# A change to a kernel

A Trainium2 kernel in raw Bass. Each change is traced through the code before it is run; then its result is given, and at the end why.

## The inputs

From the reference program:

~~~python
D_MODEL = 1024
BATCH = 1
SEQ = 512
DEPTH = 2
PLE_DIM = 256
HEAD_DIM = 64
DA_HEADS = 4
DA_V = 2 * HEAD_DIM
DA_QK = DA_HEADS * 2 * HEAD_DIM
DA_WIDTH = DA_HEADS * DA_V
MLA_HEADS = 8
MLA_NOPE = 64
MLA_ROPE = 32
MLA_V = 64
MLA_Q_RANK = 256
MLA_KV_RANK = 128
MLA_WIDTH = MLA_HEADS * MLA_V
SW_HEADS = 8
SW_KV_HEADS = 2
SW_GROUP = SW_HEADS // SW_KV_HEADS
SW_WINDOW = 128
SW_WIDTH = SW_HEADS * HEAD_DIM
N_BRANCHES = 3
REL_BUCKETS = 32
REL_MAX_DIST = 128
BIAS_HEADS = DA_HEADS + SW_HEADS
Q_BLOCK = 128
ROPE_THETA = 10000.0
EPS = 1e-6
NEG = -1e30
IN_SIZES = (DA_QK, DA_QK, DA_WIDTH, DA_WIDTH,
            MLA_Q_RANK, MLA_KV_RANK, MLA_ROPE, MLA_WIDTH,
            SW_HEADS * HEAD_DIM, SW_KV_HEADS * HEAD_DIM, SW_KV_HEADS * HEAD_DIM, SW_WIDTH,
            N_BRANCHES * D_MODEL)
IN_TOTAL = sum(IN_SIZES)
N_A_LAYERS = DEPTH // 2
N_B_LAYERS = DEPTH - N_A_LAYERS
RMS_EPS = 1e-6
RET_HEADS = D_MODEL // 256
RET_QK_DIM = D_MODEL // RET_HEADS
RET_CHUNK = 128
def setup_inputs(seed=0):
    out = dict(first_inputs(seed))
    for name, value in second_inputs(seed + 1).items():
        if name != "x":
            out[name + "_2"] = value
    return out
def setup_inputs(seed=0):
    import zlib
    import numpy as np
    out = dict(_drawn_inputs(seed))
    spreads = {}
    factors = {'mla_q_norm': 3.226,
     'sw_sinks': 3.552,
     'ret_gn_gain_2': 4.827,
     'kv_norm_2': 5.278,
     'norm_mix_post_2': 4.051,
     'norm_ffn_pre_2': 3.164,
     'norm_ffn_post_2': 4.727,
     'ffn_conv_b_2': 4.657}
    for name, (base, spread) in spreads.items():
        noise = np.random.default_rng([zlib.crc32(name.encode()), seed]).standard_normal(out[name].shape)
        drawn = base * np.exp(spread * noise) if base else spread * noise
        out[name] = __import__('jax').numpy.asarray(drawn.astype(out[name].dtype))
    for name, factor in factors.items():
        out[name] = (out[name] * factor).astype(out[name].dtype)
    return out
~~~

## The kernel

This version passes the check below. Parts that the changes do not touch are left out, as marked.

~~~python
import math
from contextlib import ExitStack, contextmanager
import numpy as np
import concourse.bass as bass
from concourse import mybir
F32 = mybir.dt.float32
F32R = mybir.dt.float32r
I32 = mybir.dt.int32
ALU = mybir.AluOpType
ACT = mybir.ActivationFunctionType
P = 128
SEQ = 512
QT = SEQ // P
D = 1024
KT = D // P
DEPTH = 2
HEAD = 64
# ... lines 18 to 20 left out
FT = DFF // P
FH = FT // 2
# ... lines 23 to 26 left out
LOWEST = -3.0e38
RING = 2
SLOT = 12
LBANKS = 4
S0, TURN, OUTB = 4, 6, 7
# ... lines 32 to 47 left out
STREAM = []
for _l in range(DEPTH):
# ... lines 50 to 56 stand in the diff
    "hi_done", "lo_done", "chunk_done",
    "dve_step", "act_step",
# ... lines 59 to 64 stand in the diff
    "stage_pe", "stage_act", "stage_dve",
    "stage_loads", "stored", "waits_passed",
)
CREDITS = {"chunk_done": RING, "lo_done": RING, "evicted": LBANKS, "scored": 2, "turned": 4,
# ... lines 69 to 82 left out
    def up(self, name, n=1):
        self.k[name] = self.k.get(name, 0) + n
# ... lines 85 to 87 left out
    def one(self, name):
        return self.add(name, 1)
    def at(self, name, plus=0):
        value = self.base.get(name, 0) + self.k.get(name, 0) + plus
        assert not isinstance(value, int) or value > 0, (name, value)
        return value
    def turns(self, n, body):
        before, c0 = dict(self.k), self.c
        body(0)
        per = {s: v - before.get(s, 0) for s, v in self.k.items()}
# ... lines 98 to 157 left out
def two_stacks_kernel(nc, d, out):
    scratch = nc.dram_tensor("bias_vectors", (2, BHEADS, RV), F32, kind="Internal").ap()
    copies = nc.dram_tensor("bias_copies", (BHEADS, P, RV), F32, kind="Internal").ap()
    with ExitStack() as ctx:
        sems = {n: ctx.enter_context(nc.semaphore(n)) for n in SEMAPHORES}
# ... lines 163 to 166 left out
        HH = sb("h_hi", [P, KT, SEQ], F32R)
        HL = sb("h_lo", [P, KT, SEQ], F32R)
# ... lines 169 to 172 left out
        COLS = sb("columns", [P, 2])
        ID = sb("ident", [P, P])
        ONES = sb("ones", [P, P])
        RSTD = sb("rstd", [P, SEQ])
        RSTD2 = sb("rstd2", [P, SEQ])
        VAR = sb("var", [P, SEQ])
        TA = sb("ta", [P, SEQ])
        TB = sb("tb", [P, SEQ])
        TC = sb("tc", [P, SEQ])
# ... lines 182 to 185 left out
        def at(name, shape, offset, dt=F32):
            size = int(np.prod(shape[1:])) * 4
            assert offset + size <= arena_bytes, (name, offset + size, arena_bytes)
            return nc.alloc_sbuf_tensor_at(name, shape, dt, offset=base + offset)
        T1 = SEQ * 4
        ZH = at("zo_hi", [P, 12, SEQ], 0, F32R)
        ZL = at("zo_lo", [P, 12, SEQ], 12 * T1, F32R)
# ... lines 193 to 219 left out
        BDA = at("bias_da", [P, 4, SEQ], o + 22 * T1)
        BSW = at("bias_sw", [P, 4, SEQ], o + 26 * T1)
# ... lines 222 to 243 left out
        M2 = at("m2", [P, KT, SEQ], 2 * FT * T1)
        SQ2 = at("sq2", [P, KT, SEQ], 0)
# ... lines 246 to 260 stand in the diff
              at("dil_mask2", [P, SEQ], 53 * T1)]
        PERM = at("perm_sb", [P, P], 51 * T1 + T1 // 2)
        DF = RSTD2
        MX, NM, DEN, ES, RC1, SINK, ST, NST, LAMC, SUBG = 0, 8, 16, 24, 32, 40, 48, 50, 56, 58
        def sm(c, n=1):
            return SM[:, c:c + n]
# ... lines 267 to 269 left out
        banks = [ctx.enter_context(nc.psum_tensor(f"bank{b}", [P, SEQ], F32)) for b in range(8)]
        block = ctx.enter_context(nc.Block())
        @block.sync
        def _(sp):
# ... lines 274 to 290 left out
                def pair(i):
                    load(w, width, 2 * i)
                    load(w, width, 2 * i + 1)
# ... lines 294 to 338 left out
        def run(e):
# ... lines 340 to 362 left out
            stage("retout", e.linear, 2, RH, RL, M2)
            stage("post_ret", e.postnorm, M2, SQ2, "mixpost0")
            for l in range(DEPTH):
# ... lines 366 to 372 stand in the diff
                stage(f"down{l}", e.linear, 2, FHI, FLO, M2)
                stage(f"postffn{l}", e.postnorm, M2, SQ2, f"ffnpost{l}")
# ... lines 375 to 381 stand in the diff
        @block.tensor
        def _(pe):
            t = Tally(pe)
            class Programs:
                mine, stage = "stage_pe", 0
# ... lines 387 to 398 left out
                    pe.wait_ge(sems["operand"], t.at("operand"))
# ... lines 400 to 405 left out
                def products(self, bank, tile, width, hi, lo, k, start, stop):
                    slot = t.c % RING
                    w = slice(tile * P, (tile + 1) * P)
                    pe.matmul(banks[bank][:], WH[slot][:, w], hi[:, k, :], start=start, stop=False)
                    pe.matmul(banks[bank][:], WH[slot][:, w], lo[:, k, :], start=False, stop=False)
                    return pe.matmul(banks[bank][:], WL[slot][:, w], hi[:, k, :], start=False, stop=stop)
                def begin(self):
                    t.up("lo_done")
                    pe.wait_ge(sems["lo_done"], t.at("lo_done", CREDITS["lo_done"]))
                def finish(self, ins):
                    ins.then_inc(sems["chunk_done"], t.one("chunk_done"))
                    t.c += 1
                def bank_free(self, of=LBANKS):
                    t.up("evicted")
                    pe.wait_ge(sems["evicted"], t.at("evicted", LBANKS - of))
# ... lines 421 to 426 left out
                def sums(self, bank, n, src, name="squared"):
                    for k in range(n):
                        t.up(name)
                        pe.wait_ge(sems[name], t.at(name))
                        ins = pe.matmul(banks[bank][:], ONES[:], src(k), start=(k == 0), stop=(k == n - 1))
                    ins.then_inc(sems["summed"], t.one("summed"))
                def prenorm(self, targets, sq):
# ... lines 434 to 442 stand in the diff
                        self.whole(j % LBANKS)
                    pe.wait_ge(sems["evicted"], t.at("evicted", LBANKS))
# ... lines 445 to 449 left out
                def attention(self, kind, l):
                    def s_unit(i, m):
                        kb, n = key_blocks(kind, i)
# ... lines 453 to 455 left out
                        pe.wait_ge(sems["scored"], t.at("scored"))
# ... lines 457 to 463 left out
                        ins.then_inc(sems["s_ready"], t.one("s_ready"))
                    def t_unit(u, i):
                        _, n = key_blocks(kind, i)
                        t.up("probs")
                        pe.wait_ge(sems["probs"], t.at("probs"))
                        t.up("pt_copied")
                        pe.wait_ge(sems["pt_copied"], t.at("pt_copied"))
                        for b in range(n):
                            ins = pe.transpose(banks[TURN][:, b * P:(b + 1) * P], SS[u % 4][:, b * P:(b + 1) * P], ID[:])
                        ins.then_inc(sems["turned"], t.one("turned"))
                    def pv_unit(n_unit, i, m):
                        kb, n = key_blocks(kind, i)
                        pe.wait_ge(sems["pt_copied"], t.at("pt_copied", CREDITS["pt_copied"]))
# ... lines 477 to 503 left out
                            pe.wait_ge(sems["evicted"], t.at("evicted", LBANKS - (1 if kind == "da" else 3)))
                            self.turn_v(VF)
                            t.up("v_token")
                            pe.wait_ge(sems["v_token"], t.at("v_token"))
                        pe.wait_ge(sems["evicted"], t.at("evicted", LBANKS))
                        t.up("o_used")
                        pe.wait_ge(sems["o_used"], t.at("o_used"))
# ... lines 511 to 528 left out
                def gates(self, l):
                    def body(it):
                        for j in range(6):
# ... lines 532 to 534 left out
                            for k in range(KT):
                                self.products(g, k, 12, HH, HL, k, k == 0, k == KT - 1)
                            for k in range(4):
# ... lines 538 to 544 stand in the diff
                            for c in range(parts):
# ... lines 546 to 551 stand in the diff
                def ple(self, l):
                    t.up("operand", 10)
                    pe.wait_ge(sems["operand"], t.at("operand"))
# ... lines 555 to 565 left out
                    def body(it):
                        for j in range(2):
                            self.whole(2 * j)
                            self.whole(2 * j + 1)
                    t.turns(FT // 2, body)
                def retention(self):
                    def body(h):
# ... lines 573 to 576 left out
                            pe.wait_ge(sems["evicted"], t.at("evicted", LBANKS))
                            if j:
                                pe.wait_ge(sems["v_token"], t.at("v_token"))
# ... lines 580 to 582 left out
                        pe.wait_ge(sems["rotated"], t.at("rotated"))
# ... lines 584 to 586 left out
                                pe.wait_ge(sems["operand"], t.at("operand"))
# ... lines 588 to 591 left out
                            ins.then_inc(sems["s_ready"], t.one("s_ready"))
                        t.up("operand", 2)
                        pe.wait_ge(sems["operand"], t.at("operand"))
                        pe.wait_ge(sems["v_token"], t.at("v_token"))
# ... lines 596 to 607 left out
                            ins = pe.matmul(banks[S0][:], ONES[:], RY[:, e, :], start=(e == 0), stop=(e == 3))
                        ins.then_inc(sems["small"], t.one("small"))
# ... lines 610 to 681 stand in the diff
        @block.scalar
        def _(act):
            t = Tally(act)
            def hi_part():
# ... lines 686 to 701 left out
            class Programs:
# ... lines 703 to 709 left out
                def setup(self):
                    act.sem_inc(sems["pt_copied"], 1)
# ... lines 712 to 721 left out
                    act.wait_ge(sems["operand"], t.at("operand"))
                    act.dma_start(scratch[0], RVF[:]).then_inc(sems["scratch"], t.add("scratch", 16))
                    act.dma_start(scratch[1], RVW[:]).then_inc(sems["scratch"], t.add("scratch", 16))
# ... lines 725 to 728 left out
                    std()
# ... lines 730 to 739 stand in the diff
                    self.v_out(CV[:])
                    t.up("operand")
                    act.wait_ge(sems["operand"], t.at("operand"))
# ... lines 743 to 745 left out
                def attention(self, kind, l):
                    def e_unit(u, m):
                        _, n = key_blocks(kind, UNITS[u][0])
                        t.up("scored")
                        act.wait_ge(sems["scored"], t.at("scored", CREDITS["scored"]))
                        if kind == "sw":
                            act.activation(sm(ES + u), sm(ST + m), ACT.Exp, bias=sm(NM + u)).then_inc(sems["act_step"], t.one("act_step"))
                        act.activation(SS[u % 4][:, 0:n * P], SS[u % 4][:, 0:n * P], ACT.Exp, bias=sm(NM + u), accum_out=sm(DEN + u)).then_inc(sems["exped"], t.one("exped"))
# ... lines 754 to 756 left out
                        act.wait_ge(sems["turned"], t.at("turned", CREDITS["turned"]))
                        t.up("pv_done")
                        act.wait_ge(sems["pv_done"], t.at("pv_done"))
                        act.copy(PT[n_unit % 2][:, 0:n * P], banks[TURN][:, 0:n * P]).then_inc(sems["pt_copied"], t.one("pt_copied"))
# ... lines 761 to 786 left out
                def gates(self, l):
                    def body(it):
                        for j in range(6):
                            hi_part()
                            t.up("gate_in")
                            act.wait_ge(sems["gate_in"], t.at("gate_in"))
# ... lines 793 to 799 stand in the diff
                    t.turns(4, body)
                def ple(self, l):
                    def body(it):
                        for j in range(2):
                            hi_part()
                            t.up("chunk_done")
                            act.wait_ge(sems["chunk_done"], t.at("chunk_done", CREDITS["chunk_done"]))
                            act.activation((TA, TB)[j][:], banks[2 * j][:], ACT.Sigmoid).then_inc(sems["gate"], t.one("gate"))
# ... lines 808 to 811 left out
                    def body(it):
                        for j in range(2):
                            hi_part()
                            hi_part()
                            t.up("gate_in")
                            act.wait_ge(sems["gate_in"], t.at("gate_in"))
                            act.activation(GL[j][:], CO[j][:], ACT.Gelu_apprx_tanh).then_inc(sems["gate"], t.one("gate"))
# ... lines 819 to 844 left out
                def dilated(self):
                    def e_unit(u):
                        t.up("scored")
                        act.wait_ge(sems["scored"], t.at("scored", CREDITS["scored"]))
                        w = dil_width(UNITS[u][0])
                        act.activation(DP[u % 2][:, 0:w], DP[u % 2][:, 0:w], ACT.Exp, bias=sm(NM + u), accum_out=sm(DEN + u)).then_inc(sems["exped"], t.one("exped"))
                    def c_unit(u):
                        i, m = UNITS[u]
                        for g in range(3):
                            _, n = key_blocks("sw" if g == 0 else "da", i)
                            t.up("turned")
                            act.wait_ge(sems["turned"], t.at("turned", CREDITS["turned"]))
                            if g == 0:
# ... lines 858 to 874 stand in the diff
        @block.vector
        def _(dve):
            t = Tally(dve)
            def lo_part():
                if t.c >= len(WIDTH):
                    return
                slot, n = t.c % RING, WIDTH[t.c] * P
                t.up("hi_done")
                dve.wait_ge(sems["hi_done"], t.at("hi_done"))
                dve.tensor_tensor(WL[slot][:, 0:n], RAW[slot][:, 0:n], WH[slot][:, 0:n].bitcast(F32), ALU.subtract).then_inc(sems["lo_done"], t.one("lo_done"))
                t.c += 1
            def passed():
                dve.sem_inc(sems["waits_passed"], 1)
            def signal(name):
                dve.sem_inc(sems[name], 1)
                t.up(name)
            def chunk():
                t.up("chunk_done")
                dve.wait_ge(sems["chunk_done"], t.at("chunk_done", CREDITS["chunk_done"]))
            def split(hi, lo, src):
                dve.tensor_copy(hi, src).then_inc(sems["dve_step"], t.one("dve_step"))
                dve.wait_ge(sems["dve_step"], t.at("dve_step"))
                dve.tensor_tensor(lo, src, hi.bitcast(F32), ALU.subtract).then_inc(sems["dve_step"], t.one("dve_step"))
                dve.wait_ge(sems["dve_step"], t.at("dve_step"))
# ... lines 899 to 904 left out
                dve.reciprocal(dst[:], VAR[:]).then_inc(sems["dve_step"], t.one("dve_step"))
                dve.wait_ge(sems["dve_step"], t.at("dve_step"))
            class Programs:
# ... lines 908 to 917 left out
                    dve.memset(ONES[:], 1.0).then_inc(sems["dve_step"], t.one("dve_step"))
                    dve.wait_ge(sems["dve_step"], t.at("dve_step"))
# ... lines 920 to 922 left out
                    dve.memset(TAB[BUCKETS:BUCKETS + 1, :], 1.0).then_inc(sems["operand"], t.one("operand"))
                    dve.wait_ge(sems["operand"], t.at("operand"))
                    dve.tensor_copy(ANG[:], POSI[:]).then_inc(sems["dve_step"], t.one("dve_step"))
                    dve.wait_ge(sems["dve_step"], t.at("dve_step"))
                    dve.tensor_scalar(ANG[:], ANG[:], COLS[:, 0:1], None, ALU.mult).then_inc(sems["dve_step"], t.one("dve_step"))
                    dve.wait_ge(sems["dve_step"], t.at("dve_step"))
                    dve.tensor_scalar(TC[:], ANG[:], 1.0 / (2 * math.pi), None, ALU.mult).then_inc(sems["dve_step"], t.one("dve_step"))
                    dve.wait_ge(sems["dve_step"], t.at("dve_step"))
                    dve.tensor_scalar(TC[:], TC[:], MAGIC, None, ALU.add).then_inc(sems["dve_step"], t.one("dve_step"))
                    dve.wait_ge(sems["dve_step"], t.at("dve_step"))
                    dve.tensor_scalar(TC[:], TC[:], -MAGIC, None, ALU.add).then_inc(sems["dve_step"], t.one("dve_step"))
                    dve.wait_ge(sems["dve_step"], t.at("dve_step"))
                    for part in (TWO_PI_A, TWO_PI_B, TWO_PI_C):
                        dve.scalar_tensor_tensor(ANG[:], TC[:], -part, ANG[:], ALU.mult, ALU.add).then_inc(sems["dve_step"], t.one("dve_step"))
                        dve.wait_ge(sems["dve_step"], t.at("dve_step"))
                    dve.tensor_scalar(TB[:], ANG[:], math.pi / 2, None, ALU.add).then_inc(sems["dve_step"], t.one("dve_step"))
                    dve.wait_ge(sems["dve_step"], t.at("dve_step"))
# ... lines 940 to 1063 left out
                    def evict(dst, bank, s=None):
                        if s is None:
                            dve.tensor_tensor(dst, banks[bank][:], RSTD[:], ALU.mult).then_inc(sems["evicted"], t.one("evicted"))
                            dve.wait_ge(sems["evicted"], t.at("evicted", CREDITS["evicted"]))
                        else:
                            dve.scalar_tensor_tensor(dst, banks[bank][:], s, RSTD[:], ALU.mult, ALU.mult).then_inc(sems["evicted"], t.one("evicted"))
                            dve.wait_ge(sems["evicted"], t.at("evicted", CREDITS["evicted"]))
# ... lines 1071 to 1156 left out
                def gates(self, l):
                    def body(it):
                        for j in range(6):
                            b, g, T_ = j % 3, 2 * (j % 2), (TA, TB)[j % 2]
# ... lines 1161 to 1165 left out
                            if b == 0:
                                dve.tensor_tensor(TC[:], T_[:], banks[g + 1][:], ALU.mult).then_inc(sems["evicted"], t.one("evicted"))
                                dve.wait_ge(sems["evicted"], t.at("evicted", CREDITS["evicted"]))
                            else:
                                dve.tensor_tensor(T_[:], T_[:], banks[g + 1][:], ALU.mult).then_inc(sems["evicted"], t.one("evicted"))
                                dve.wait_ge(sems["evicted"], t.at("evicted", CREDITS["evicted"]))
                                dve.tensor_tensor(TC[:], TC[:], T_[:], ALU.add).then_inc(sems["dve_step"], t.one("dve_step"))
                                dve.wait_ge(sems["dve_step"], t.at("dve_step"))
                            if b == 2:
# ... lines 1175 to 1181 stand in the diff
                                lo_part()
                                chunk()
                            n = bass.ds(2 * it + j, 1)
                            dve.tensor_copy(m[:, n, :].rearrange("p o n -> p (o n)"), banks[j][:]).then_inc(sems["evicted"], t.one("evicted"))
                    t.turns(4, body)
                def ple(self, l):
                    for k in range(KT):
                        dve.tensor_copy(HH[:, k, :], X[:, k, :]).then_inc(sems["dve_step"], t.one("dve_step"))
# ... lines 1190 to 1241 left out
                def retention(self):
                    t.up("stage_loads", 48)
                    dve.wait_ge(sems["stage_loads"], t.at("stage_loads"))
                    def body(h):
# ... lines 1246 to 1286 left out
                        for e in range(4):
                            T_ = (TA, TB)[e % 2]
# ... lines 1289 to 1293 left out
                            dve.scalar_tensor_tensor(TC[:], RY[:, e, :], gn, RSTD2[:], ALU.mult, ALU.mult).then_inc(sems["dve_step"], t.one("dve_step"))
# ... lines 1295 to 1297 left out
                            dve.tensor_tensor(TC[:], TC[:], T_[:], ALU.mult).then_inc(sems["dve_step"], t.one("dve_step"))
                            dve.wait_ge(sems["dve_step"], t.at("dve_step"))
                            n = bass.ds(4 * h + e, 1)
                            split(RH[:, n, :].rearrange("p o n -> p (o n)"), RL[:, n, :].rearrange("p o n -> p (o n)"), TC[:])
                    t.turns(RET_HEADS, body)
# ... lines 1303 to 1375 stand in the diff
def tiles(w, columns):
    columns = np.asarray(columns)
# ... lines 1378 to 1385 left out
def chunks(parts, width):
    a = np.concatenate(parts, 1)
    return np.ascontiguousarray(a.reshape(P, -1, width * P).transpose(1, 0, 2))
# ... lines 1389 to 1392 left out
def lay_out(a):
# ... lines 1394 to 1423 left out
    parts = []
# ... lines 1425 to 1429 left out
    kv, q = a["att_w_kv_2"], a["att_w_q_2"][0]
    parts = []
# ... lines 1432 to 1438 stand in the diff
        w[f"up{l}"] = chunks(interleave(plain(up, 0, FT), plain(up, DFF, FT)), 8)
        w[f"down{l}"] = chunks(plain(a["ffn_w_down_2"][l]), FH)
# ... lines 1441 to 1444 left out
    for n in GAINS:
# ... lines 1446 to 1448 left out
        else:
            src = {"pre": "norm_pre", "post": "norm_post", "mixpre": "norm_mix_pre_2", "mixpost": "norm_mix_post_2",
# ... lines 1451 to 1475 left out
~~~

## The check

Each version is built for the chip and then run in the instruction-level simulator with its race detector on. The run must end, and the outputs must be finite and agree with the reference within bounds. A version can fail by a data race, a semaphore race, a deadlock, NaN or inf, wrong values, a read of memory that it has not written, or a refusal by the build. The simulator fills memory that was never written with NaN and refuses most reads of bytes that still belong to an earlier tile.

## Change 1, to the kernel above

~~~diff
--- before.py
+++ after.py
@@ -50,7 +50,7 @@
     STREAM += [(f"lat{_l}", 7, 8), (f"da{_l}", 16, 8), (f"mla{_l}", 8, 8), (f"sw{_l}", 8, 8),
                (f"gate{_l}", 24, 12), (f"wout{_l}", 8, 8), (f"ple{_l}", 8, 10)]
 STREAM += [("ret", 48, 8), ("retout", 16, 8), ("up0", 44, 8), ("down0", 16, FH),
-           ("dil", 48, 12), ("wo", 8, 8), ("up1", 44, 8), ("down1", 16, FH)]
+           ("dil", 72, 8), ("wo", 8, 8), ("up1", 44, 8), ("down1", 16, FH)]
 WIDTH = [w for _, n, w in STREAM for _ in range(n)]
 SEMAPHORES = (
     "loaded", "scratch", "spread", "biased", "raw0", "raw1",
@@ -59,6 +59,7 @@
     "evicted",
     "squared", "summed", "var_ready", "std_ready",
     "operand",
+    "operand_hi",
     "s_ready", "scored", "exped", "probs", "turned", "pt_copied", "pv_done", "o_used",
     "v_turned", "v_token", "z_ready", "gate_in", "gate", "swapped", "rotated", "y_copied", "centred",
     "small",
@@ -246,15 +247,14 @@
         GE = [at(f"conv_in{n}", [P, SEQ + 2], (2 * FT + 2 * n) * T1) for n in range(2)]
         CO = [at(f"conv_out{n}", [P, SEQ], (2 * FT + 4 + n) * T1) for n in range(2)]
         GL = [at(f"gelu{n}", [P, SEQ], (2 * FT + 6 + n) * T1) for n in range(2)]
-        DH = at("dil_hi", [P, KT, SEQ], 0, F32R)
-        DL = at("dil_lo", [P, KT, SEQ], KT * T1, F32R)
-        H2H = at("h2_hi", [P, KT, SEQ], 16 * T1, F32R)
-        H2L = at("h2_lo", [P, KT, SEQ], 24 * T1, F32R)
-        DQ = at("dil_q", [P, 3, SEQ], 32 * T1)
-        DK = at("dil_k", [P, 3, SEQ], 35 * T1)
-        DVT = at("dil_vt", [P, 3, QT, P], 38 * T1)
-        DP = [at(f"dil_p{n}", [P, 10 * P], 41 * T1 + n * 5 * P * 8) for n in range(2)]
-        DPT = [at(f"dil_pt{n}", [P, SEQ], 46 * T1 + n * T1) for n in range(3)]
+        DO = at("dil_out", [P, KT, SEQ], 0)
+        H2H = at("h2_hi", [P, KT, SEQ], 8 * T1, F32R)
+        H2L = at("h2_lo", [P, KT, SEQ], 16 * T1, F32R)
+        DQ = [at(f"dil_q{n}", [P, 3, SEQ], (24 + 9 * n) * T1) for n in range(2)]
+        DK = [at(f"dil_k{n}", [P, 3, SEQ], (27 + 9 * n) * T1) for n in range(2)]
+        DVT = [at(f"dil_vt{n}", [P, 3, QT, P], (30 + 9 * n) * T1) for n in range(2)]
+        DP = [at(f"dil_p{n}", [P, 10 * P], 42 * T1 + n * 5 * P * 8) for n in range(2)]
+        DPT = [at(f"dil_pt{n}", [P, SEQ], 47 * T1 + n * T1) for n in range(2)] + [VAR]
         DC = at("dil_cos", [P, SEQ], 49 * T1)
         DS = at("dil_sin", [P, SEQ], 50 * T1)
         DM = [at("dil_mask0", [P, 2 * P], 51 * T1), at("dil_mask1", [P, SEQ], 52 * T1),
@@ -366,7 +366,7 @@
                 if l == 1:
                     stage("pre_dil", e.prenorm, [(HH, HL, "kv"), (H2H, H2L, "mixpre1")], SQ2)
                     stage("dil", e.dilated)
-                    stage("wo", e.linear, 1, DH, DL, M2)
+                    stage("wo", e.linear, 1, H2H, H2L, M2, DO)
                     stage("post_dil", e.postnorm, M2, SQ2, "mixpost1")
                 stage(f"preffn{l}", e.prenorm, [(HH, HL, f"ffnpre{l}")], SQ2)
                 stage(f"up{l}", e.ffn_up, l)
@@ -375,7 +375,9 @@
         def key_blocks(kind, i):
             n = min(i + 1, 2) if kind == "sw" else i + 1
             return i + 1 - n, n
-        DILS = ((4, 5, 3), (0, 1, 2))
+        DAUX, DSCORES = 2, (3, 4, 5)
+        def dil_bank(par, x):
+            return (par + x) % 2
         def dil_width(i):
             return (key_blocks("sw", i)[1] + 2 * (i + 1)) * P
         UNITS = [(i, m) for i in range(QT) for m in range(2)]
@@ -434,9 +436,9 @@
                     self.sums(OUTB, KT, lambda k: sq[:, k, :])
                 def postnorm(self, m, sq, g):
                     self.sums(OUTB, KT, lambda k: sq[:, k, :])
-                def turn_v(self, src):
+                def turn_v(self, src, bank=TURN):
                     for b in range(QT):
-                        ins = pe.transpose(banks[TURN][:, b * P:(b + 1) * P], src[:, b * P:(b + 1) * P], ID[:])
+                        ins = pe.transpose(banks[bank][:, b * P:(b + 1) * P], src[:, b * P:(b + 1) * P], ID[:])
                     ins.then_inc(sems["v_turned"], t.one("v_turned"))
                 def latents(self, l):
                     for j in range(7):
@@ -538,7 +540,9 @@
                                 ins = self.products(g + 1, KT + k, 12, ZH, ZL, 4 * b + k, k == 0, k == 3)
                             self.finish(ins)
                     t.turns(4, body)
-                def linear(self, parts, hi, lo, m):
+                def linear(self, parts, hi, lo, m, src=None):
+                    if src is not None:
+                        t.up("operand", KT)
                     def body(it):
                         for j in range(2):
                             self.bank_free(2)
@@ -546,6 +550,8 @@
                                 self.begin()
                                 n = WIDTH[t.c]
                                 for k in range(n):
+                                    if src is not None and isinstance(it, int) and it + j == 0:
+                                        pe.wait_ge(sems["operand"], t.at("operand", k + 1 - KT))
                                     ins = self.products(j, k, n, hi, lo, c * n + k, c + k == 0, c == parts - 1 and k == n - 1)
                                 self.finish(ins)
                     t.turns(4, body)
@@ -610,72 +616,93 @@
                         self.sums(S0 + 1, 4, lambda e: RSQ[:, e, :])
                     t.turns(RET_HEADS, body)
                 def dilated(self):
-                    def group(g):
-                        for a in range(3):
-                            hi, lo = (H2H, H2L) if a == 0 else (HH, HL)
-                            self.bank_free(3)
-                            for k in range(KT):
-                                n = a * KT + k
-                                if n % 12 == 0:
-                                    self.begin()
-                                ins = self.products(a, n % 12, 12, hi, lo, k, k == 0, k == KT - 1)
-                                if n % 12 == 11:
-                                    self.finish(ins)
-                        for a in range(2):
+                    def tiles_of(par, x, ks):
+                        hi, lo = (H2H, H2L) if x % 3 == 0 else (HH, HL)
+                        if ks[0] == 0:
+                            self.bank_free(2)
+                            self.begin()
+                        for k in ks:
+                            ins = self.products(dil_bank(par, x), k, 8, hi, lo, k, k == 0, k == KT - 1)
+                        if ks[-1] == KT - 1:
+                            self.finish(ins)
+                    def post(x, begun):
+                        if x % 3 < 2:
                             t.up("operand")
                             pe.wait_ge(sems["operand"], t.at("operand"))
-                            pe.matmul(banks[3][:], PERM[:], (TA if a == 0 else TB)[:], start=True, stop=True).then_inc(sems["swapped"], t.one("swapped"))
+                            if x % 3 == 0:
+                                pe.wait_ge(sems["v_token"], t.at("v_token"))
+                            else:
+                                pe.wait_ge(sems["rotated"], t.at("rotated"))
+                            pe.matmul(banks[DAUX][:], PERM[:], (TA, TB)[x % 3][:], start=True, stop=True).then_inc(sems["swapped"], t.one("swapped"))
                             t.up("rotated")
+                        else:
+                            pe.wait_ge(sems["evicted"], t.at("evicted", LBANKS - begun))
                             pe.wait_ge(sems["rotated"], t.at("rotated"))
-                        pe.wait_ge(sems["evicted"], t.at("evicted", LBANKS))
-                        self.turn_v(DF)
-                        t.up("v_token")
-                        pe.wait_ge(sems["v_token"], t.at("v_token"))
-                    def s_unit(u):
+                            self.turn_v(DF, DAUX)
+                            t.up("v_token")
+                    def s_unit(par, u):
                         i, m = UNITS[u]
                         r = slice(64 * m, 64 * m + 64)
                         t.up("scored")
-                        pe.wait_ge(sems["scored"], t.at("scored"))
+                        pe.wait_ge(sems["scored"], t.at("scored", CREDITS["scored"] - 1))
                         for g in range(3):
                             kb, n = key_blocks("sw" if g == 0 else "da", i)
-                            ins = pe.matmul(banks[DILS[u % 2][g]][:, 0:n * P], DQ[r, g, i * P:(i + 1) * P],
-                                            DK[r, g, kb * P:(kb + n) * P], start=True, stop=True)
+                            ins = pe.matmul(banks[DSCORES[g]][:, 0:n * P], DQ[par][r, g, i * P:(i + 1) * P],
+                                            DK[par][r, g, kb * P:(kb + n) * P], start=True, stop=True)
                         ins.then_inc(sems["s_ready"], t.one("s_ready"))
-                    def t_unit(u):
+                    def t_group(u, g):
                         i, m = UNITS[u]
-                        t.up("probs")
-                        pe.wait_ge(sems["probs"], t.at("probs"))
-                        at_ = 0
-                        for g in range(3):
-                            _, n = key_blocks("sw" if g == 0 else "da", i)
-                            t.up("pt_copied")
-                            pe.wait_ge(sems["pt_copied"], t.at("pt_copied"))
-                            for b in range(n):
-                                ins = pe.transpose(banks[TURN][:, b * P:(b + 1) * P], DP[u % 2][:, at_ + b * P:at_ + (b + 1) * P], ID[:])
-                            ins.then_inc(sems["turned"], t.one("turned"))
-                            at_ += n * P
-                    def pv_unit(u):
+                        at_ = sum(key_blocks("sw" if f == 0 else "da", i)[1] for f in range(g)) * P
+                        t.up("pt_copied")
+                        pe.wait_ge(sems["pt_copied"], t.at("pt_copied"))
+                        for b in range(key_blocks("sw" if g == 0 else "da", i)[1]):
+                            ins = pe.transpose(banks[TURN][:, b * P:(b + 1) * P], DP[u % 2][:, at_ + b * P:at_ + (b + 1) * P], ID[:])
+                        ins.then_inc(sems["turned"], t.one("turned"))
+                    def pv_unit(par, u):
                         i, m = UNITS[u]
                         pe.wait_ge(sems["pt_copied"], t.at("pt_copied", CREDITS["pt_copied"]))
+                        if u == 0:
+                            t.up("o_used")
+                            pe.wait_ge(sems["o_used"], t.at("o_used"))
                         r = slice(64 * m, 64 * m + 64)
                         for g in range(3):
                             kb, n = key_blocks("sw" if g == 0 else "da", i)
                             for b in range(n):
-                                ins = pe.matmul(banks[OUTB][r, i * P:(i + 1) * P], DVT[:, g, kb + b, 64 * m:64 * m + 64],
+                                ins = pe.matmul(banks[OUTB][r, i * P:(i + 1) * P], DVT[par][:, g, kb + b, 64 * m:64 * m + 64],
                                                 DPT[g][:, b * P:(b + 1) * P], start=(g + b == 0), stop=(g == 2 and b == n - 1))
                         ins.then_inc(sems["pv_done"], t.one("pv_done"))
-                    def body(it):
-                        for g in range(3):
-                            group(g)
-                        t.up("o_used")
-                        pe.wait_ge(sems["o_used"], t.at("o_used"))
-                        s_unit(0)
+                    def pair(par, more):
+                        nxt = 1 - par
                         for u in range(len(UNITS)):
                             if u + 1 < len(UNITS):
-                                s_unit(u + 1)
-                            t_unit(u)
-                            pv_unit(u)
-                    t.turns(8, body)
+                                s_unit(par, u + 1)
+                            if u == 0:
+                                if more:
+                                    tiles_of(nxt, 0, range(KT))
+                                post(8, more)
+                            if more:
+                                tiles_of(nxt, u + 1, range(0, 3))
+                                post(u, True)
+                            t.up("probs")
+                            pe.wait_ge(sems["probs"], t.at("probs"))
+                            for g, ks in enumerate((range(3, 5), range(5, 7), range(7, 8))):
+                                t_group(u, g)
+                                if more:
+                                    tiles_of(nxt, u + 1, ks)
+                            pv_unit(par, u)
+                        if more:
+                            pe.wait_ge(sems["rotated"], t.at("rotated"))
+                            s_unit(nxt, 0)
+                    for x in range(9):
+                        tiles_of(0, x, range(KT))
+                        if x < 8:
+                            post(x, False)
+                    pe.wait_ge(sems["rotated"], t.at("rotated"))
+                    s_unit(0, 0)
+                    def body(it):
+                        pair(0, True)
+                        pair(1, not isinstance(it, int) or it < KT // 2 - 1)
+                    t.turns(KT // 2, body)
             e = Programs()
             e.t = t
             run(e)
@@ -730,10 +757,10 @@
                 def postnorm(self, m, sq, g):
                     squares(KT, lambda k: m[:, k, :], lambda k: sq[:, k, :])
                     std()
-                def v_out(self, dst):
+                def v_out(self, dst, bank=TURN):
                     t.up("v_turned")
                     act.wait_ge(sems["v_turned"], t.at("v_turned"))
-                    act.copy(dst, banks[TURN][:].rearrange("p (b k) -> p b k", b=QT)).then_inc(sems["v_token"], t.one("v_token"))
+                    act.copy(dst, banks[bank][:].rearrange("p (b k) -> p b k", b=QT)).then_inc(sems["v_token"], t.one("v_token"))
                 def latents(self, l):
                     for j in range(7):
                         hi_part()
@@ -793,7 +820,10 @@
                             T_ = (TA, TB)[j % 2]
                             act.activation(T_[:], T_[:], ACT.Sigmoid).then_inc(sems["gate"], t.one("gate"))
                     t.turns(4, body)
-                def linear(self, parts, hi, lo, m):
+                def linear(self, parts, hi, lo, m, src=None):
+                    if src is not None:
+                        for k in range(KT):
+                            act.copy(hi[:, k, :], src[:, k, :]).then_inc(sems["operand_hi"], t.one("operand_hi"))
                     def body(it):
                         for j in range(2 * parts):
                             hi_part()
@@ -858,17 +888,31 @@
                                 act.wait_ge(sems["pv_done"], t.at("pv_done", CREDITS["pv_done"]))
                             act.copy(DPT[g][:, 0:n * P], banks[TURN][:, 0:n * P]).then_inc(sems["pt_copied"], t.one("pt_copied"))
                         t.up("pv_done")
-                    def body(it):
-                        for g in range(3):
-                            hi_part()
-                            hi_part()
-                            self.v_out(DVT[:, g])
-                        e_unit(0)
+                    def pair(par, more):
+                        nxt = 1 - par
                         for u in range(len(UNITS)):
+                            if more:
+                                hi_part()
                             if u + 1 < len(UNITS):
                                 e_unit(u + 1)
+                            if u == 0:
+                                self.v_out(DVT[par][:, 2], DAUX)
+                                if more:
+                                    hi_part()
+                            elif more and u % 3 == 2:
+                                self.v_out(DVT[nxt][:, u // 3], DAUX)
                             c_unit(u)
-                    t.turns(8, body)
+                        if more:
+                            e_unit(0)
+                    for x in range(9):
+                        hi_part()
+                        if x % 3 == 2 and x < 8:
+                            self.v_out(DVT[0][:, x // 3], DAUX)
+                    e_unit(0)
+                    def body(it):
+                        pair(0, True)
+                        pair(1, not isinstance(it, int) or it < KT // 2 - 1)
+                    t.turns(KT // 2, body)
             e = Programs()
             e.t = t
             run(e)
@@ -1175,7 +1219,12 @@
                                 n = bass.ds(2 * it + j // 3, 1)
                                 split(YH[:, n, :].rearrange("p o n -> p (o n)"), YL[:, n, :].rearrange("p o n -> p (o n)"), TC[:])
                     t.turns(4, body)
-                def linear(self, parts, hi, lo, m):
+                def linear(self, parts, hi, lo, m, src=None):
+                    if src is not None:
+                        for k in range(KT):
+                            t.up("operand_hi")
+                            dve.wait_ge(sems["operand_hi"], t.at("operand_hi"))
+                            dve.tensor_tensor(lo[:, k, :], src[:, k, :], hi[:, k, :].bitcast(F32), ALU.subtract).then_inc(sems["operand"], t.one("operand"))
                     def body(it):
                         for j in range(2):
                             for c in range(parts):
@@ -1303,73 +1352,88 @@
                 def dilated(self):
                     t.up("stage_loads", 96)
                     dve.wait_ge(sems["stage_loads"], t.at("stage_loads"))
-                    def body(it):
+                    def evict(par, x):
+                        chunk()
+                        g, bank = x // 3, banks[dil_bank(par, x)]
+                        if x % 3 == 0:
+                            dve.scalar_tensor_tensor(TA[:], bank[:], float(HEAD ** -0.5), RSTD[:], ALU.mult, ALU.mult).then_inc(sems["evicted"], t.one("evicted"))
+                        else:
+                            dve.tensor_tensor((TB if x % 3 == 1 else DF)[:], bank[:], RSTD[:], ALU.mult).then_inc(sems["evicted"], t.one("evicted"))
+                        dve.wait_ge(sems["evicted"], t.at("evicted", CREDITS["evicted"]))
+                        if x % 3 < 2:
+                            signal("operand")
+                            dst, T_ = ((DQ, TA), (DK, TB))[x % 3]
+                            dve.tensor_tensor(dst[par][:, g, :], T_[:], DC[:], ALU.mult).then_inc(sems["dve_step"], t.one("dve_step"))
+                    def rotate(par, x):
+                        dst = ((DQ, DK)[x % 3])[par][:, x // 3, :]
+                        t.up("swapped")
+                        dve.wait_ge(sems["swapped"], t.at("swapped"))
+                        dve.tensor_tensor(TC[:], banks[DAUX][:], DS[:], ALU.mult).then_inc(sems["dve_step"], t.one("dve_step"))
+                        dve.wait_ge(sems["dve_step"], t.at("dve_step"))
+                        dve.tensor_tensor(dst, dst, TC[:], ALU.add).then_inc(sems["rotated"], t.one("rotated"))
+                    def u1(u):
+                        i, m = UNITS[u]
+                        t.up("s_ready")
+                        dve.wait_ge(sems["s_ready"], t.at("s_ready"))
+                        if u >= 2:
+                            t.up("turned", 3)
+                            dve.wait_ge(sems["turned"], t.at("turned", CREDITS["turned"]))
+                        at_ = 0
                         for g in range(3):
-                            lo_part()
-                            chunk()
-                            dve.scalar_tensor_tensor(TA[:], banks[0][:], float(HEAD ** -0.5), RSTD[:], ALU.mult, ALU.mult).then_inc(sems["evicted"], t.one("evicted"))
-                            dve.wait_ge(sems["evicted"], t.at("evicted", CREDITS["evicted"]))
-                            lo_part()
-                            chunk()
-                            dve.tensor_tensor(TB[:], banks[1][:], RSTD[:], ALU.mult).then_inc(sems["evicted"], t.one("evicted"))
-                            dve.wait_ge(sems["evicted"], t.at("evicted", CREDITS["evicted"]))
-                            dve.tensor_tensor(DF[:], banks[2][:], RSTD[:], ALU.mult).then_inc(sems["evicted"], t.one("evicted"))
-                            dve.wait_ge(sems["evicted"], t.at("evicted", CREDITS["evicted"]))
-                            for a, dst in enumerate((DQ, DK)):
-                                T_ = (TA, TB)[a]
-                                signal("operand")
-                                dve.tensor_tensor(dst[:, g, :], T_[:], DC[:], ALU.mult).then_inc(sems["dve_step"], t.one("dve_step"))
-                                dve.wait_ge(sems["dve_step"], t.at("dve_step"))
-                                t.up("swapped")
-                                dve.wait_ge(sems["swapped"], t.at("swapped"))
-                                dve.tensor_tensor(TC[:], banks[3][:], DS[:], ALU.mult).then_inc(sems["dve_step"], t.one("dve_step"))
-                                dve.wait_ge(sems["dve_step"], t.at("dve_step"))
-                                dve.tensor_tensor(dst[:, g, :], dst[:, g, :], TC[:], ALU.add).then_inc(sems["rotated"], t.one("rotated"))
-                                dve.wait_ge(sems["rotated"], t.at("rotated"))
-                        def u1(u):
-                            i, m = UNITS[u]
-                            t.up("s_ready")
-                            dve.wait_ge(sems["s_ready"], t.at("s_ready"))
-                            if u >= 2:
-                                t.up("turned", 3)
-                                dve.wait_ge(sems["turned"], t.at("turned", CREDITS["turned"]))
-                            at_ = 0
-                            for g in range(3):
-                                w = key_blocks("sw" if g == 0 else "da", i)[1] * P
-                                full = 2 * P if g == 0 else SEQ
-                                passed()
-                                dve.tensor_tensor_reduce(DP[u % 2][:, at_:at_ + w], banks[DILS[u % 2][g]][:, 0:w],
-                                        DM[g][:, full - w:full], 1.0, LOWEST, ALU.add, ALU.max, sm((MX, RC1, ES)[g] + u)).then_inc(sems["dve_step"], t.one("dve_step"))
-                                dve.wait_ge(sems["dve_step"], t.at("dve_step"))
-                                at_ += w
-                            dve.tensor_tensor(sm(MX + u), sm(MX + u), sm(RC1 + u), ALU.max).then_inc(sems["dve_step"], t.one("dve_step"))
-                            dve.wait_ge(sems["dve_step"], t.at("dve_step"))
-                            dve.tensor_tensor(sm(MX + u), sm(MX + u), sm(ES + u), ALU.max).then_inc(sems["dve_step"], t.one("dve_step"))
-                            dve.wait_ge(sems["dve_step"], t.at("dve_step"))
-                            dve.tensor_scalar(sm(NM + u), sm(MX + u), -1.0, None, ALU.mult).then_inc(sems["scored"], t.one("scored"))
-                        def u2(u):
-                            w = dil_width(UNITS[u][0])
-                            t.up("exped")
-                            dve.wait_ge(sems["exped"], t.at("exped"))
-                            dve.reciprocal(sm(RC1 + u), sm(DEN + u)).then_inc(sems["dve_step"], t.one("dve_step"))
-                            dve.wait_ge(sems["dve_step"], t.at("dve_step"))
-                            dve.tensor_scalar(DP[u % 2][:, 0:w], DP[u % 2][:, 0:w], sm(RC1 + u), None, ALU.mult).then_inc(sems["probs"], t.one("probs"))
-                        u1(0)
+                            w = key_blocks("sw" if g == 0 else "da", i)[1] * P
+                            full = 2 * P if g == 0 else SEQ
+                            passed()
+                            dve.tensor_tensor_reduce(DP[u % 2][:, at_:at_ + w], banks[DSCORES[g]][:, 0:w],
+                                    DM[g][:, full - w:full], 1.0, LOWEST, ALU.add, ALU.max, sm((MX, RC1, ES)[g] + u)).then_inc(sems["dve_step"], t.one("dve_step"))
+                            dve.wait_ge(sems["dve_step"], t.at("dve_step"))
+                            at_ += w
+                        dve.tensor_tensor(sm(MX + u), sm(MX + u), sm(RC1 + u), ALU.max).then_inc(sems["dve_step"], t.one("dve_step"))
+                        dve.wait_ge(sems["dve_step"], t.at("dve_step"))
+                        dve.tensor_tensor(sm(MX + u), sm(MX + u), sm(ES + u), ALU.max).then_inc(sems["dve_step"], t.one("dve_step"))
+                        dve.wait_ge(sems["dve_step"], t.at("dve_step"))
+                        dve.tensor_scalar(sm(NM + u), sm(MX + u), -1.0, None, ALU.mult).then_inc(sems["scored"], t.one("scored"))
+                    def u2(u):
+                        w = dil_width(UNITS[u][0])
+                        t.up("exped")
+                        dve.wait_ge(sems["exped"], t.at("exped"))
+                        dve.reciprocal(sm(RC1 + u), sm(DEN + u)).then_inc(sems["dve_step"], t.one("dve_step"))
+                        dve.wait_ge(sems["dve_step"], t.at("dve_step"))
+                        dve.tensor_scalar(DP[u % 2][:, 0:w], DP[u % 2][:, 0:w], sm(RC1 + u), None, ALU.mult).then_inc(sems["probs"], t.one("probs"))
+                    def pair(par, more, it):
+                        nxt = 1 - par
                         for u in range(len(UNITS)):
                             if u + 1 < len(UNITS):
                                 u1(u + 1)
-                            u2(u)
+                            if more:
+                                lo_part()
+                                if u == 0:
+                                    evict(nxt, 0)
+                                    lo_part()
+                                if u % 3 < 2:
+                                    rotate(nxt, u)
+                            if u + 1 < len(UNITS):
+                                u2(u + 1)
+                            if more:
+                                evict(nxt, u + 1)
                         t.up("turned", 6)
                         t.up("pv_done", len(UNITS))
                         dve.wait_ge(sems["pv_done"], t.at("pv_done", CREDITS["pv_done"]))
-                        z = bass.ds(it, 1)
-                        zh = DH[:, z, :].rearrange("p o n -> p (o n)")
-                        zl = DL[:, z, :].rearrange("p o n -> p (o n)")
-                        dve.tensor_copy(zh, banks[OUTB][:]).then_inc(sems["dve_step"], t.one("dve_step"))
-                        dve.wait_ge(sems["dve_step"], t.at("dve_step"))
-                        dve.tensor_tensor(zl, banks[OUTB][:], zh.bitcast(F32), ALU.subtract).then_inc(sems["o_used"], t.one("o_used"))
-                        dve.wait_ge(sems["o_used"], t.at("o_used", CREDITS["o_used"]))
-                    t.turns(8, body)
+                        z = bass.ds(2 * it + par, 1)
+                        dve.tensor_scalar(DO[:, z, :].rearrange("p o n -> p (o n)"), banks[OUTB][:], 1.0, None, ALU.mult).then_inc(sems["o_used"], t.one("o_used"))
+                        if more:
+                            u1(0)
+                            u2(0)
+                    for x in range(9):
+                        lo_part()
+                        evict(0, x)
+                        if x % 3 < 2:
+                            rotate(0, x)
+                    u1(0)
+                    u2(0)
+                    def body(it):
+                        pair(0, True, it)
+                        pair(1, not isinstance(it, int) or it < KT // 2 - 1, it)
+                    t.turns(KT // 2, body)
             e = Programs()
             e.t = t
             run(e)
@@ -1432,7 +1496,7 @@
     for n in range(KT):
         for g in range(3):
             parts += plain(q, D * g + P * n, 1) + plain(kv, D * g + P * n, 1) + plain(kv, 3 * D + D * g + P * n, 1)
-    w["dil"] = chunks(parts, 12)
+    w["dil"] = chunks(parts, 8)
     w["wo"] = chunks(plain(a["att_w_o_2"][0]), 8)
     for l in range(DEPTH):
         up = a["ffn_w_up_2"][l]
~~~

### Trace

1. Hunks in order.
 - STREAM: `("dil", 72, 8)` replaces 48 chunks of 12 tiles.
 - SEMAPHORES: adds `operand_hi`.
 - Arena: DH/DL become one plain `DO`. H2H/H2L move. DQ, DK and DVT are doubled. DP and DPT move, and `DPT[2]` is now `VAR`.
 - Stage `wo`: H2H/H2L with source DO.
 - `DILS` becomes DAUX=2 and DSCORES=(3,4,5), with `dil_bank` over banks 0 and 1.
 - PE: `turn_v` gets a bank, `linear` gets `src`, and `dilated` overlaps the next head pair's projection with this pair's attention.
 - ACT: `v_out` gets a bank, `linear` copies hi parts, and `dilated` is reordered.
 - DVE: `linear` makes lo parts. `dilated` is reordered and writes DO once.
 - Host: `chunks(parts, 8)`.

2. Weight layout. 8 pairs × 9 matrices × 8 k tiles = 576 tiles, which equals 72·8 and the former 48·12. `parts` runs q, k, v per g, matching x%3 and x//3, and `products(..., k, 8, ...)` takes tile k of one chunk. Consumption is 9 in the prologue plus 7·9 in pairs with `more` = 72. ACT calls `hi_part` twice at u=0 and once at u=1..7, so 9 per pair; DVE calls `lo_part` the same number of times. A `turns` body holds 18 chunks, so slot parity repeats.

3. Is `more` false at the end of `t.turns(KT // 2, body)`? It needs the last trip to arrive as the int 3. The rest of `turns` is left out. The printed part does pass int 0 first. Nothing printed contradicts a last trip run in Python, and the verdict does not rest on an unseen line here.

4. Arena, T1 = 2048 B. DO 0–8, H2H 8–16, H2L 16–24. DQ0 24–27, DK0 27–30, DVT0 30–33 (3·4·128·4 = 6144 B = 3 T1); the second set is 33–42. DP is 5120 B each: 42–44.5 and 44.5–47. DPT 47 and 48; DC 49. There is no overlap. SQ2 at 0–8 is clear of H2H during `pre_dil`. During `wo`, M2 at 44–52 is clear of DO and H2. VAR is 512 fp32 wide, fits a four-block copy, and is not used by the printed `dilated` code for variance.

5. Projection banks. `bank_free(2)` raises k and waits for k+4-2. With four initial credits that is evictions ≥ k-2. Bank for (par,x) is (par+x)%2; (0,7) uses bank 1, (0,8) bank 0, (1,0) bank 1, (1,1) bank 0. Alternation therefore continues across pairs, and the tile two back has been evicted. `post(8, more)` with `begun`=1 waits for evictions ≥ k-1, which includes tile 8 and leaves out the just-begun (nxt,0). With `more` false it waits for all. This closes.

6. Bank DAUX. `post` x%3=0 waits `v_token`, so the preceding ACT copy has read the bank. x%3=1 waits `rotated` of x=0, and x%3=2 waits `rotated` of x=1. The three users are serialized. DVE reads only after `swapped`, ACT only after `v_turned`.

7. TA, TB, DF and TC reuse. TA is rewritten by `evict` three tiles on, after `rotate` waited `swapped` (PE read done) and its `dve_step` wait covered the `T_*DC` read. DF is rewritten after a later `chunk_done`, and PE issued `turn_v` before finishing that chunk; the Trainium skill (TensorE) states matmuls complete in program order. The dropped wait on `rotated` raises a question about TC: does the next `rotate` overwrite it during the old add? PE's next swap first waits `rotated` in `post`, so `swapped` carries that order. In `rotate` the add also follows a `dve_step` wait covering the product in dst.

8. Score banks are now single. `s_unit` waits k + CREDITS-1 = k+1; with two credits, that means k-1 `scored` increments. So s_unit(1) waits until DVE finished reading unit 0. `scored` comes after the waited `dve_step` reads of all three banks.

9. DP[u%2]. u1(2) counts 3 and waits for unit 0's transposes. Units 2..7 count 18, then `t.up("turned", 6)` makes 24 = 8·3. u1(0) of the next pair follows the wait for all eight `pv_done`, so DP[0] and DP[1] are both free.

10. First trip for a deadlock, u=0. PE issues s_unit(1), then tiles (1,0) on chunk 9. DVE does u1(1), `lo_part`, evict(1,0). ACT does `hi_part`, e_unit(1), waits `v_turned`, which PE's `post(8)` gives without needing ACT's later items, then a second `hi_part`. PE starts (1,1), takes `operand`, swaps TA. DVE rotates, runs u2(1) on ACT's exp, and waits for chunk (1,1). PE has `probs` for unit 0 from u2(0), alternates with ACT's c_unit(0), and finishes the chunk. Nobody waits in a circle. If setup prepared a chunk ahead, the second `hi_part` needs only chunk 9 finished, which PE reaches before needing further ACT work.

11. Middle, u=2. Tiles (1,3) begin after evict(1,1). `post(2)` needs evict(1,2), which DVE ran at the end of u=1, then transposes DF. ACT's v_out(DVT[1][0]) follows e_unit(3) and precedes c_unit(2), while PE sends `v_turned` before `t_group(2,0)`. At u=5 the same happens for g=1. At u=7, tile 8 is evicted; DVE waits the eight pv results, writes DO, then runs u1(0) on PE's s_unit(nxt,0), whose `rotated` wait covers x=7.

12. DQ, DK, DVT. The nxt copies were last read in the pair before; DVE's `pv_done` wait orders its writes. ACT's writes follow `v_turned`, issued by PE after those reads. DVT[par][2] is written at u=0 of its own pair. With `more`, `post(0, True)` waits `v_token` before pv_unit(0).

13. Suspicion: in the last pair no `post(0)` waits that token, so does pv_unit read DVT[1][2] early? ACT runs `v_out` before `c_unit(0)`, and PE waits `pt_copied` from that unit's third copy. The Trainium skill gives ScalarE a strict FIFO, and that wait stands three copies after the DVT write; two of those copies waited for PE to answer an earlier one. The skill does not state ACT completion order in those words. PE's own last-matmul signalling is a different engine, so a small residue stays.

14. OUTB and DPT. pv_unit(0) waits `o_used`, so DVE has drained the former pair; its increment sits on the instruction reading OUTB. PE waits at u==0 once per pair, matching one increment. DPT, VAR included, is overwritten only after the preceding `pv_done` checked at g=0.

15. `wo`. ACT copies DO[k] into F32R H2H with `operand_hi`; DVE waits it, subtracts into H2L, and raises `operand`. PE does `t.up("operand", 8)` and waits at k-7 for tile k of trip 0, so each hi/lo pair precedes its first read. The j=1 tile inherits all eight. The final DO write lost its wait on `o_used`. Stage-crossing code is left out; `linear` itself ends with an unwaited M2 write that `postnorm` reads on ACT, so this depends on that same boundary and nothing printed convicts it.

16. Correction to step 13's weight: the same reliance is absent in pairs with `more`, so only the final pair depends on it. Values, counts, banks and space agree elsewhere. The riskiest new access is PE's read of DVT[1][2] in the last pair, covered by `pe.wait_ge(sems["pt_copied"], t.at("pt_copied", CREDITS["pt_copied"]))` after ACT's in-order work. The forecast is a pass, with the unseen stage boundary and last-trip handling as remaining doubt.

Verdict before the run: it passes the check (chance of passing: 73 in 100).

### Result

The version passed the check.

## Why change 1 passed

A near version failed with a data race:

~~~text
PsumBankConflict: PSUM bank conflict (core 0): PE WRITE(bank3) and the earlier PE WRITE(bank3) both use PSUM bank 3, partitions 0-31, and nothing orders them: the earlier instruction is PE instruction #9129 and engine PE is only synchronized with PE instructions through #9104. PSUM collision: two Tensor Engine matmuls from different row tiles (stationary operands at SBUF partitions 0 and 64, tiling mode 64x128) write the same PSUM bank quadrant (partitions 0-127 and 0-127) without ordering. The PE array runs different row tiles of one tiling mode concurrently; on trn2 this is NRT error 1004 (PSUM_COLLISION) at 4 or more fp32 columns per matmul and silently wrong sums at 1-2 columns.
[cut]
~~~

From that version to this one:

~~~diff
--- before.py
+++ after.py
@@ -626,5 +626,5 @@
                         if ks[-1] == KT - 1:
                             self.finish(ins)
-                    def post(x):
+                    def post(x, begun):
                         if x % 3 < 2:
                             t.up("operand")
@@ -637,5 +637,5 @@
                             t.up("rotated")
                         else:
-                            pe.wait_ge(sems["evicted"], t.at("evicted", LBANKS))
+                            pe.wait_ge(sems["evicted"], t.at("evicted", LBANKS - begun))
                             pe.wait_ge(sems["rotated"], t.at("rotated"))
                             self.turn_v(DF, DAUX)
@@ -645,5 +645,5 @@
                         r = slice(64 * m, 64 * m + 64)
                         t.up("scored")
-                        pe.wait_ge(sems["scored"], t.at("scored", -1))
+                        pe.wait_ge(sems["scored"], t.at("scored", CREDITS["scored"] - 1))
                         for g in range(3):
                             kb, n = key_blocks("sw" if g == 0 else "da", i)
@@ -680,8 +680,8 @@
                                 if more:
                                     tiles_of(nxt, 0, range(KT))
-                                post(8)
+                                post(8, more)
                             if more:
                                 tiles_of(nxt, u + 1, range(0, 3))
-                                post(u)
+                                post(u, True)
                             t.up("probs")
                             pe.wait_ge(sems["probs"], t.at("probs"))
@@ -697,5 +697,5 @@
                         tiles_of(0, x, range(KT))
                         if x < 8:
-                            post(x)
+                            post(x, False)
                     pe.wait_ge(sems["rotated"], t.at("rotated"))
                     s_unit(0, 0)
~~~

The place most likely to break is the score banks. `DILS` gave units two bank sets; `DSCORES = (3, 4, 5)` makes every unit write the same three. Successive units alternate m, so their operands start at partition 0, then 64: different row tiles writing one bank.

`pe.wait_ge(sems["scored"], t.at("scored", CREDITS["scored"] - 1))` keeps it right. With two credits it waits for k + 1, meaning k - 1 real increments, so unit 1 waits for unit 0. DVE raises `scored` after `s_ready` and its bank reads, which orders the earlier matmuls before the later ones.

The near version had `t.at("scored", -1)`: k - 1, credits included, so a unit's matmuls did not wait for the one before. Its message names bank 3, PE against PE, partitions 0 and 64; the pair is likely g = 0 of two successive units. The rule is in the message and in the Trainium skill on PSUM: different row tiles may not write one bank and quadrant at the same time; software must order them.

The same diff changes `LBANKS - begun`. Without it, `post(2, ...)` would wait for an eviction of tile (nxt,3), which PE finishes only later: a deadlock by the code, not run.

On a chip. No chip run of this version is shown, and a pass in the simulator leaves that open.

The trace in hindsight. The forecast was right. Step 8 decided it: its k + 1 and k - 1 recount correctly, and that wait is what the near version lacked. It argued only that DVE had finished reading; it did not name the row tiles at partitions 0 and 64, so the PE-against-PE hazard was closed without being seen. Step 5 also closed the `begun` wait correctly. One sentence is false: step 3 says that the verdict does not rest on an unseen line, but if the last trip did not arrive as the int 3, `more` would stay true and the last pair would ask for nine chunks beyond the 72 of `dil`; step 16 then lists last-trip handling as a doubt. Step 3 rested on the left-out rest of `turns`, step 10 on unseen setup and step 15 on the unseen stage boundary; the pass settles these for the simulator only, as it does the doubt of step 13 about DVT[1][2], which the trace ranked as riskiest.

To carry over. When two sets of PSUM banks are merged into one, recount the credit wait before each write, and check whether successive matmuls into a bank quadrant come from different row tiles of one tiling mode, since queue order does not separate those.
